# A change to a kernel

A Trainium2 kernel in raw Bass for eight cores. Each change is traced through the code before it is run; then its result is given, and at the end why.

## The inputs

From the reference program:

~~~python
D_MODEL = 1024
BATCH = 8
SEQ = 2048
DEPTH = 1
DEC_BATCH = 128
DEC_SEQ = 1
PAST_LEN = 16384
RET_HEADS = 4
RET_DK = 128
RET_DV = 256
RET_QK = RET_HEADS * RET_DK
RET_V = RET_HEADS * RET_DV
GDN_HEADS = 8
GDN_DK = 128
GDN_DV = 128
GDN_QK = GDN_HEADS * GDN_DK
GDN_V = GDN_HEADS * GDN_DV
CONV_W = 4
CONV_CH = 2 * GDN_QK + GDN_V
CHUNK = 64
N_MEM = 256
X_HEADS = 4
X_HD = D_MODEL // X_HEADS
D_FF = ((8 * D_MODEL + 3 * 256 - 1) // (3 * 256)) * 256
ROPE_BASE = 10000.0
EPS = 1e-6
IN_SIZES = (RET_QK, RET_QK, RET_V, RET_V, CONV_CH, GDN_V, GDN_HEADS, GDN_HEADS, D_MODEL, D_MODEL)
D_IN = RET_QK * 2 + RET_V * 2 + CONV_CH + GDN_V + 2 * GDN_HEADS + 2 * D_MODEL
def setup_inputs(seed: int = 0) -> dict:
    key = jax.random.key(seed)
    ks = jax.random.split(key, 40)
    f32 = jnp.float32
    L = DEPTH
    def nrm(k, shape, scale):
        return jax.random.normal(k, shape, f32) * scale
    def gain(k, shape):
        return 1.0 + 0.01 * jax.random.normal(k, shape, f32)
    dt = jnp.exp(jax.random.uniform(ks[0], (L, GDN_HEADS), f32, math.log(1e-3), math.log(1e-1)))
    dt_bias = dt + jnp.log(-jnp.expm1(-dt))
    a_log = jnp.log(jax.random.uniform(ks[1], (L, GDN_HEADS), f32, 1.0, 16.0))
    return {
        'x_prompt': nrm(ks[2], (BATCH, SEQ, D_MODEL), 1.0),
        'x_sample': nrm(ks[3], (DEC_BATCH, DEC_SEQ, D_MODEL), 1.0),
        'state_ret': nrm(ks[4], (L, DEC_BATCH, RET_HEADS, RET_DK, RET_DV), 0.1),
        'state_gdn': nrm(ks[5], (L, DEC_BATCH, GDN_HEADS, GDN_DK, GDN_DV), 0.1),
        'state_conv': nrm(ks[6], (L, DEC_BATCH, CONV_W - 1, CONV_CH), 1.0),
        'cache_mem_k': nrm(ks[7], (L, DEC_BATCH, N_MEM, X_HEADS, X_HD), 1.0),
        'cache_mem_v': nrm(ks[8], (L, DEC_BATCH, N_MEM, X_HEADS, X_HD), 1.0),
        'mem_prompt': nrm(ks[9], (BATCH, N_MEM, D_MODEL), 1.0),
        'norm_mix_g': gain(ks[10], (L, D_MODEL)),
        'w_in': nrm(ks[11], (L, D_MODEL, D_IN), D_MODEL ** -0.5),
        'ret_gn_g': gain(ks[12], (L, RET_V)),
        'w_branch_a': nrm(ks[13], (L, RET_V, D_MODEL), RET_V ** -0.5),
        'gdn_conv_w': nrm(ks[14], (L, CONV_W, CONV_CH), CONV_W ** -0.5),
        'gdn_a_log': a_log,
        'gdn_dt_bias': dt_bias,
        'gdn_norm_g': gain(ks[15], (L, GDN_DV)),
        'w_branch_b': nrm(ks[16], (L, GDN_V, D_MODEL), GDN_V ** -0.5),
        'w_out': nrm(ks[17], (L, D_MODEL, D_MODEL), D_MODEL ** -0.5),
        'norm_x_g': gain(ks[18], (L, D_MODEL)),
        'mem_norm_g': gain(ks[19], (L, D_MODEL)),
        'w_xq': nrm(ks[20], (L, D_MODEL, D_MODEL), D_MODEL ** -0.5),
        'w_xk': nrm(ks[21], (L, D_MODEL, D_MODEL), D_MODEL ** -0.5),
        'w_xv': nrm(ks[22], (L, D_MODEL, D_MODEL), D_MODEL ** -0.5),
        'w_xo': nrm(ks[23], (L, D_MODEL, D_MODEL), D_MODEL ** -0.5),
        'norm_ffn_g': gain(ks[24], (L, D_MODEL)),
        'w_gate': nrm(ks[25], (L, D_MODEL, D_FF), D_MODEL ** -0.5),
        'w_up': nrm(ks[26], (L, D_MODEL, D_FF), D_MODEL ** -0.5),
        'w_down': nrm(ks[27], (L, D_FF, D_MODEL), D_FF ** -0.5),
        'norm_final_g': gain(ks[28], (D_MODEL,)),
    }
~~~

## The kernel

This version passes the check below. Parts that the changes do not touch are left out, as marked.

~~~python
from contextlib import ExitStack
import math
import numpy as np
import concourse.bass as bass
import concourse.mybir as mybir
from concourse.bass_utils import run_bass_kernel_spmd
F32 = mybir.dt.float32
BF16 = mybir.dt.bfloat16
AF = mybir.ActivationFunctionType
ALU = mybir.AluOpType
AXX = mybir.AxisListType.X
NCORES = 8
# ... lines 13 to 16 left out
RH, RDK, RDV = 4, 128, 256
# ... lines 18 to 25 left out
NT = TB // 128
# ... lines 27 to 36 left out
    blk = lambda b: (idx[:, None] // b) == (idx[None, :] // b)
# ... lines 38 to 66 left out
WC = 256
NQ = 1024 // WC
CPT = WC // 128
# ... lines 70 to 112 left out
    def to(self, name, key, by=1):
        stage = STAGE.get(name, name)
        self.total[stage] = self.total.get(stage, 0) + by
        assert (name, key) not in self.values, (name, key)
        self.values[name, key] = self.total[stage]
        return self.sem(name), by
# ... lines 119 to 126 left out
    def bank(self, key):
        return self.noted("bank", key)
# ... lines 129 to 133 left out
    def wait_ge(self, name, key):
        v, stage = self.book.value(name, key), STAGE.get(name, name)
        if self.seen.get(stage, 0) < v:
            self.seen[stage] = v
            self.e.wait_ge(self.book.sem(name), v)
# ... lines 139 to 141 left out
    def take(self, key, n, name, free):
        while self.ring % n or (self.spare is not None and self.ring <= self.spare < self.ring + n):
            self.ring = (self.ring + 1) % 8
        b = self.ring
        for i in range(b, b + n):
            if i in self.held:
                self.wait_ge(*self.held[i])
            self.held[i] = (name, free)
        self.ring = (b + n) % 8
        self.book.note("bank", key, b)
        return b
def merge(*gens):
    gens = list(gens)
    while gens:
        for g in list(gens):
            try:
# ... lines 158 to 163 stand in the diff
        for i, g in enumerate(list(gens)):
            try:
                next(g)
            except StopIteration:
                gens.remove(g)
            if i == 0:
                next(fill, None)
        next(fill, None)
def weight_plan():
    full = lambda W: [(W, 0, 8, h * WC, WC) for h in range(NQ)]
    proj = [("w_in", 0, 8, c0, n) for _, c0, n, _ in PROJ_TILES]
# ... lines 175 to 177 left out
    post = full("w_out") + full("w_xq") + full("w_xo")
    for c0, n in FF_TILES:
        post += [("w_gate", 0, 8, c0, n), ("w_up", 0, 8, c0, n)]
    for h in range(NQ):
        post += [("w_down", r0, nk, h * WC, WC) for r0, nk in DOWN_PARTS]
    plan = full("w_xk") + full("w_xv") + full("w_xk") + proj + [("ph", n, 0, 0, 0) for n in range(1)] + branch
    for _ in range(NBLK - 1):
        plan += proj + post + branch
    return plan + post, len(proj), len(branch), len(post)
# ... lines 187 to 193 stand in the diff
    di = lambda name, shape: nc.dram_tensor(name, list(shape), F32, kind="ExternalInput").ap()
    do = lambda name, shape: nc.dram_tensor(name, list(shape), F32, kind="ExternalOutput").ap()
    xp = di("xp", [SEQ, D]); memp = di("memp", [NMEM, D])
    xs = di("xs", [NS, D]); sret = di("sret", [NS, RH, RDK, RDV]); sgdn = di("sgdn", [NS, GH, GDK, GDV])
    sconv = di("sconv", [NS, 3, CONV_CH]); cmk = di("cmk", [NS, NMEM, D]); cmv = di("cmv", [NS, NMEM, D])
# ... lines 199 to 211 left out
    with ExitStack() as es:
        K = Book(nc, es, first)
        space = [es, ""]
        sbt = lambda name, shape, dt=BF16: space[0].enter_context(nc.sbuf_tensor(name + space[1], list(shape), dt))
        PS = es.enter_context(nc.psum_tensor("PS", [128, 4096], F32))
        PSB = PS[:, :].bitcast(BF16)
        pb = lambda b, n=512, off=0: PS[:, b * 512 + off: b * 512 + off + n]
        pbb = lambda b, n=1024, off=0: PSB[:, b * 1024 + off: b * 1024 + off + n]
        h3 = lambda ap, i=128: ap.rearrange("p (h i) -> p h i", i=i)
# ... lines 221 to 235 left out
        for i, key in enumerate(plan):
# ... lines 237 to 240 left out
        for key, i in first_use.items():
# ... lines 242 to 306 left out
        def dve_norm_rows(E, P, n, xt):
            E.wait_ge("norm_sq", (n, P.nt - 1))
            E.e.tensor_scalar(out=P.sscol[0:P.tw, 0:P.nt], in0=P.sscol[0:P.tw, 0:P.nt], scalar1=1.0 / D, scalar2=EPS, op0=ALU.mult, op1=ALU.add).then_inc(*K.to("norm_ms", n))
# ... lines 310 to 312 left out
        def dve_norm_cols(E, P, n, gcol, dst, free):
            if free is not None:
                E.wait_ge(*free)
            for t in range(P.nt):
# ... lines 317 to 319 left out
                E.e.tensor_tensor(out=o, in0=pbb(b).rearrange("p (k i) -> p k i", i=128)[:, :, 0:P.tw],
                                  in1=gcol[:, 0:8].unsqueeze(2).to_broadcast([128, 8, P.tw]), op=ALU.mult).then_inc(*K.to("norm_T", (n, t)))
# ... lines 322 to 356 left out
        CINB = [sbt(f"CIN{i}", [128, 4 * (3 + TB)], F32) for i in range(2)]
        D1, GBm = [t[:, 0:1024] for t in CINB]
        CIN = [CINB[i // 4][:, (i % 4) * (3 + TB):(i % 4 + 1) * (3 + TB)] for i in range(8)]
        CEDGE = [t[:, :].rearrange("p (c t) -> p c t", t=3 + TB) for t in CINB]
        OG = sbt("OG", [128, 8 * TB], F32)
# ... lines 362 to 375 left out
        gsmT = [GS[:, t * 64:(t + 1) * 64] for t in range(NT)]
        GS3 = GS[:, :].rearrange("p (t c) -> p t c", c=64)
        N0 = [sbt(f"N0_{g}", [128, 512]) for g in range(2)]; N0T = [sbt(f"N0T_{g}", [128, 512]) for g in range(2)]
        WA = [sbt(f"WA_{g}", [128, 1024]) for g in range(2)]; WB = [sbt(f"WB_{g}", [128, 1024]) for g in range(2)]
# ... lines 380 to 388 stand in the diff
        RNS = [D1, GBm]
        wav = [WA[g][:, :].rearrange("p (h a i) -> p h a i", a=2, i=128) for g in range(2)]
        wbv = [WB[g][:, :].rearrange("p (h a i) -> p h a i", a=2, i=128) for g in range(2)]
        OR = ORX[:, 0:8 * TB]
# ... lines 393 to 402 left out
        tau_before = lambda blk, tau: (blk, tau - 1) if tau else (blk - 1, NT - 1)
        h4 = lambda ap: ap.rearrange("p (h a i) -> p h a i", a=2, i=128)
# ... lines 405 to 472 left out
        def act_sproj(E, kind, ncols, o):
            if kind in PJ_KINDS:
                key = pj_key(kind, o)
                E.wait_ge("mm", key)
                E.e.activation(out=pj_dst(kind, o, ncols), in_=pb(K.bank(key), ncols)[0:NS, :], func=AF.Copy).then_inc(*K.to("pj", key))
# ... lines 478 to 484 left out
        def dve_srope(E, kind, dst, scale):
# ... lines 486 to 495 left out
            for hf in range(2):
                E.wait_ge("s_rope", (kind, hf, 2))
                E.e.tensor_tensor(out=dst[hf], in0=dst[hf], in1=T1s[hf], op=ALU.add).then_inc(*K.to("s_rope", (kind, hf, 3)))
# ... lines 499 to 502 left out
        def dve_sprep(E):
            E.wait_ge("pj", pj_key("ba", 0))
            E.e.tensor_scalar(out=gs[:, 0:8], in0=BAs[:, 0:8], scalar1=-1.0, scalar2=None, op0=ALU.mult).then_inc(*K.to("s_dt", 0))
            E.e.tensor_tensor(out=gs[:, 8:16], in0=BAs[:, 8:16], in1=dtb_bc[0:NS, :], op=ALU.add).then_inc(*K.to("s_dt", 1))
# ... lines 507 to 553 left out
        def dve_sv(E):
# ... lines 555 to 559 left out
            for n in range(2):
                sl = slice(n * 512, (n + 1) * 512)
# ... lines 562 to 567 left out
        def act_sprep(E):
# ... lines 569 to 592 left out
            E.e.activation(out=EGB, in_=pb(K.bank("egb"), 128), func=AF.Copy).then_inc(*K.to("s_egb", 0))
            E.wait_ge("s_tr", "kTr")
            E.e.activation(out=kTr, in_=pb(K.bank(("st", "kTr")), 64), func=AF.Copy).then_inc(*K.to("s_fm", "kTr"))
# ... lines 596 to 665 left out
        def pe_smix(E):
            for s in range(NS + 1):
                b = s - 1
                if b >= 0:
                    E.wait_ge("s_srb", b); E.wait_ge("s_fm", "qTr")
                    bb = E.take(("sbo", b), 1, "s_or", b)
# ... lines 672 to 685 left out
                if b < NS:
                    E.wait_ge("s_v3", 3); E.wait_ge("s_bv3", 3); E.wait_ge("s_split", ("bv", 1, 4))
                    ba = E.take(("sra", b), 2, "s_sr", (b, RH - 1))
# ... lines 689 to 693 left out
                    for h in range(GH):
                        o = PS[:, bk * 512 + h * 128: bk * 512 + (h + 1) * 128]
                        E.e.matmul(o, lhsT=kTs[:, h * NS + b:h * NS + b + 1].to_broadcast([128, 128]), rhs=SGin[b % 3][:, h * 128:(h + 1) * 128], start=True, stop=False)
# ... lines 697 to 700 left out
        def dve_smix(E):
            for s in range(NS + 1):
                yield
                yield
                b = s
                if b < NS:
                    S, ba = SRin[b % 3], K.bank(("sra", b))
                    E.wait_ge("s_a", b); E.wait_ge("s_srp", (b, RH - 1)); E.wait_ge("s_fm", "kTr")
                    for h in range(RH):
# ... lines 710 to 716 stand in the diff
                    for h in range(GH):
# ... lines 718 to 723 stand in the diff
                b = s - 1
                if b >= 0:
                    E.wait_ge("s_sg", (b, GH - 1))
                    if b == 0:
# ... lines 728 to 730 left out
                    E.e.activation(out=SGob, in_=SGin[b % 3], func=AF.Copy).then_inc(*K.to("s_sgb", b))
                    E.wait_ge("s_b", b)
                    E.e.activation(out=hb(OR_s[:, :])[:, :, b], in_=pb(K.bank(("sbo", b)), 8), func=AF.Copy).then_inc(*K.to("s_or", b))
                yield
                if b >= 0:
                    E.wait_ge("s_o", b)
                    E.e.activation(out=hb(OG_s[:, :])[:, :, b], in_=pb(K.bank(("sgo", b)), 8), func=AF.Copy).then_inc(*K.to("s_og", b))
                b = s
                if b < NS:
                    S = SRin[b % 3]
                    E.wait_ge(f"s_ret_in{b % 3}", b)
                    for h in range(RH):
                        sl = slice(h * 256, (h + 1) * 256)
                        E.e.activation(out=S[:, sl], in_=S[:, sl], func=AF.Copy, scale=float(_GAM[h])).then_inc(*K.to("s_srp", (b, h)))
                yield
                if b < NS:
                    S = SGin[b % 3]
                    E.wait_ge("s_k", b)
                    for h in range(GH):
                        sl = slice(h * 128, (h + 1) * 128)
                        E.e.activation(out=S[:, sl], in_=S[:, sl], func=AF.Copy, scale=EGB[:, b * 8 + h:b * 8 + h + 1]).then_inc(*K.to("s_sgp", (b, h)))
                yield
                if b < NS:
# ... lines 754 to 758 left out
                    E.e.activation(out=SRob, in_=SRin[b % 3], func=AF.Copy).then_inc(*K.to("s_srb", b))
                yield
        def act_snorm(E):
            E.wait_ge("s_og", NS - 1); E.wait_ge("s_or", NS - 1); E.wait_ge("mm", (SB, "gb", 7))
            E.e.activation(out=Q.MRG[:, :], in_=OG_s[:, :], func=AF.Square).then_inc(*K.to("rn_sq", SB))
            E.e.activation(out=Q.ORg[:, :], in_=OR_s[:, :], func=AF.Copy).then_inc(*K.to("gn_b", SB))
# ... lines 765 to 772 left out
            E.e.activation(out=OG_s[:, 0:64], in_=pb(b, 64, 128), func=AF.Copy).then_inc(*K.to("gn_mu", SB))
# ... lines 774 to 790 left out
        def dve_snorm(E):
# ... lines 792 to 800 left out
            E.e.scalar_tensor_tensor(out=var, in0=var, scalar=-1.0, in1=pb(K.bank("snorm"), 64, 192), op0=ALU.mult, op1=ALU.add).then_inc(*K.to("gn_var", SB))
# ... lines 802 to 808 left out
            E.e.tensor_tensor(out=hb(OR_s[:, :]), in0=hb(OR_s[:, :]), in1=ggn_c[:, 0:8].unsqueeze(2).to_broadcast([128, 8, NS]), op=ALU.mult).then_inc(*K.to("gn_o", (SB, 2)))
# ... lines 810 to 836 left out
        def act_sxattn(E, b):
# ... lines 838 to 840 left out
            for n in range(4):
                E.e.activation(out=Vcb[:, n * 512:(n + 1) * 512], in_=Vc[n], func=AF.Copy).then_inc(*K.to("s_vcb", (b, n)))
# ... lines 843 to 902 left out
        mo = [OG[:, i * WC:(i + 1) * WC] for i in range(4)]
# ... lines 904 to 1189 left out
        def pe_ret(E, blk):
            for tau in range(NT):
# ... lines 1192 to 1204 left out
                for hp in range(2):
# ... lines 1206 to 1208 left out
                    if (blk, tau) != (0, 0):
                        E.wait_ge("ret_sb", (tau_before(blk, tau), 1))
# ... lines 1211 to 1229 left out
        def dve_ret(E, blk):
            for tau in range(NT):
# ... lines 1232 to 1234 left out
                if key != (0, 0):
                    E.wait_ge("ret_omm", (tau_before(*key), 1))
# ... lines 1237 to 1239 left out
                if key != (0, 0):
                    E.wait_ge("ret_smm", (tau_before(*key), 1))
# ... lines 1242 to 1245 left out
                for hp in range(2):
                    yield
                    E.wait_ge("ret_smm", (key, hp))
                    if key != (0, 0):
                        E.wait_ge("ret_sb", (tau_before(*key), hp))
                    for hh in range(2):
                        h = hp * 2 + hh
                        E.e.scalar_tensor_tensor(out=SR[:, h * RDV:(h + 1) * RDV], in0=SR[:, h * RDV:(h + 1) * RDV], scalar=float(_GAM[h] ** 128),
                                                 in1=pb(K.bank(("rs", key, hp)), 256, hh * 256), op0=ALU.mult, op1=ALU.add).then_inc(*K.to("ret_s", (key, hp, hh)))
            yield
        def act_ret(E, blk):
            for tau in range(NT):
# ... lines 1258 to 1260 left out
                for hp in range(2):
# ... lines 1262 to 1270 left out
                    E.e.activation(out=dst, in_=o, func=AF.Copy).then_inc(*K.to("ret_of", (key, hp)))
                    E.e.activation(out=cols(OGg), in_=o, func=AF.Copy).then_inc(*K.to("ret_ob", (key, hp)))
                    E.e.activation(out=cols(ORg), in_=o, func=AF.Square).then_inc(*K.to("ret_o", (key, hp)))
                for hp in range(2):
# ... lines 1275 to 1277 left out
                    E.e.activation(out=SRb[:, hp * 512:(hp + 1) * 512], in_=SR[:, hp * 512:(hp + 1) * 512], func=AF.Copy).then_inc(*K.to("ret_sb", (key, hp)))
            yield
        def dve_setup(E, blk, tau):
            gsm, key, c0 = gsmT[tau], (blk, tau), tau * 128
            before = tau_before(blk, tau) if key != (0, 0) else None
            E.wait_ge("sm_nc", blk)
            if before:
                E.wait_ge("n0", (before, 1))
            if tau == 0 and blk:
                E.wait_ge("rn_o", (blk - 1, 1))
            E.e.tensor_tensor(out=h3(GBm[:, :]), in0=tri_f[:, :].unsqueeze(1).to_broadcast([128, 8, 128]),
                              in1=gsm[:, 8:16].unsqueeze(2).to_broadcast([128, 8, 128]), op=ALU.mult).then_inc(*K.to("su_g2", key))
            yield
            E.wait_ge("su_egc", key)
            if before:
                E.wait_ge("ptg", (before, 1))
            b = K.bank(("su", key))
            E.e.tensor_tensor(out=h3(D1[:, :]), in0=h3(PS[:, b * 512: b * 512 + 1024]), in1=mincl[:, :].unsqueeze(1).to_broadcast([128, 8, 128]),
                              op=ALU.add).then_inc(*K.to("su_dm", key))
            yield
            E.wait_ge("l2_n", (blk, 0))
            if blk or tau > 1:
                bb, bt = divmod(blk * NT + tau - 2, NT)
                E.wait_ge("rec_mm", ((bb, bt), 1))
# ... lines 1302 to 1306 left out
            E.e.scalar_tensor_tensor(out=h3(GBm[:, :]), in0=h3(D1[:, :]), scalar=-1.0, in1=gsm[:, 0:8].unsqueeze(2).to_broadcast([128, 8, 128]),
# ... lines 1308 to 1310 left out
        def pe_setup(E, blk, tau):
# ... lines 1312 to 1317 left out
            yield
            yield
            yield
            yield
# ... lines 1322 to 1328 stand in the diff
            E.e.activation(out=GBm, in_=PS[:, b * 512: b * 512 + 1024], func=AF.Exp).then_inc(*K.to("su_egc", key))
            yield
            E.wait_ge("su_dm", key)
            for h in range(GH):
                E.e.activation(out=D1[:, h * 128:(h + 1) * 128], in_=D1[:, h * 128:(h + 1) * 128], func=AF.Exp,
                               bias=gsm[:, 16 + h:17 + h]).then_inc(*K.to("su_ex", key if h == GH - 1 else (key, h)))
            yield
# ... lines 1336 to 1346 stand in the diff
            E.wait_ge("l2_n", (blk, 0)); E.wait_ge("l2_n", (blk, 8)); E.wait_ge("qkv", (blk, 23))
            bk = E.take(("kk", key), 1, "n0", key); bqk = E.take(("qk", key), 1, "ptg", key); bt = E.take(("kt", key), 1, "vtg", key)
            for hh in range(4):
                h = g * 4 + hh
                ks = GK[:, h * TB + c0: h * TB + c0 + 128]
                E.e.matmul(pb(bk, 128, hh * 128), lhsT=ks, rhs=ks, start=True, stop=True)
                E.e.matmul(pb(bqk, 128, hh * 128), lhsT=ks, rhs=GQ[:, h * TB + c0: h * TB + c0 + 128], start=True, stop=True)
                E.e.transpose(pbb(bt, 128, hh * 128), ks, ident_b[:])
                ins = E.e.transpose(pbb(bt, 128, 512 + hh * 128), GV[:, h * TB + c0: h * TB + c0 + 128], ident_b[:])
# ... lines 1356 to 1359 left out
            for hh in range(4):
                ins = E.e.transpose(pbb(b, 128, hh * 128), N0[g][:, hh * 128:(hh + 1) * 128], ident_b[:])
            ins.then_inc(*K.to("n0t_mm", key))
            for l in range(4):
                yield
                if l == 0:
                    E.wait_ge("wa", (key, 1)); E.wait_ge("wb", (key, 1))
                else:
                    E.wait_ge("lv_cb", (key, l - 1))
# ... lines 1369 to 1381 stand in the diff
                yield
                if l == 0:
                    E.wait_ge("lv_a", (key, 3)); E.wait_ge("lv_b", (key, 3)); E.wait_ge("mo", (key, 2))
                else:
                    E.wait_ge("x_a", (key, l - 1)); E.wait_ge("x_b", (key, l - 1))
                b1 = E.take(("v1", key, l), 1, "v1", (key, l))
                b2 = None if last else E.take(("v2", key, l), 1, "v2", (key, l))
                for hh in range(4):
                    ins = E.e.matmul(pb(b1, 128, hh * 128), lhsT=MO[g][l][:, hh * 128:(hh + 1) * 128], rhs=WA[g][:, hh * 256 + 128: hh * 256 + 256], start=True, stop=True)
                    if not last:
                        ins = E.e.matmul(pb(b2, 128, hh * 128), lhsT=MOT[g][l][:, hh * 128:(hh + 1) * 128], rhs=WB[g][:, hh * 256 + 128: hh * 256 + 256], start=True, stop=True)
# ... lines 1393 to 1395 left out
                if not last:
                    E.wait_ge("v2", (key, l))
                b3 = E.take(("x1", key, l), 1, "ttf" if last else "x_a", key if last else (key, l))
                b4 = None if last else E.take(("x2", key, l), 1, "x_b", (key, l))
                for hh in range(4):
                    ins = E.e.matmul(pb(b3, 128, hh * 128), lhsT=WB[g][:, hh * 256 + 128: hh * 256 + 256], rhs=V1s[g][:, hh * 128:(hh + 1) * 128], start=True, stop=True)
                    if not last:
                        ins = E.e.matmul(pb(b4, 128, hh * 128), lhsT=WA[g][:, hh * 256 + 128: hh * 256 + 256], rhs=V2s[g][:, hh * 128:(hh + 1) * 128], start=True, stop=True)
                ins.then_inc(*K.to("x_mm", (key, l)))
        def dve_chain(E, blk, tau, g):
            key = ((blk, tau), g)
            gsm, sl = gsmT[tau], slice(g * 512, (g + 1) * 512)
            before = (tau_before(blk, tau), g) if (blk, tau) != (0, 0) else None
            m16b = m16[:, :].unsqueeze(1).to_broadcast([128, 4, 128])
            idb4 = ident_b[:, :].unsqueeze(1).to_broadcast([128, 4, 128])
            yield
# ... lines 1412 to 1421 stand in the diff
            E.e.tensor_tensor(out=wav[g][:, :, 0, :], in0=h3(N0[g][:, :]), in1=m16b, op=ALU.mult).then_inc(*K.to("wa", (key, 0)))
            E.wait_ge("wa", (key, 0))
            E.e.tensor_tensor(out=wav[g][:, :, 1, :], in0=wav[g][:, :, 0, :], in1=idb4, op=ALU.add).then_inc(*K.to("wa", (key, 1)))
            E.wait_ge("n0t", key)
            E.e.tensor_tensor(out=wbv[g][:, :, 0, :], in0=h3(N0T[g][:, :]), in1=m16b, op=ALU.mult).then_inc(*K.to("wb", (key, 0)))
            E.wait_ge("wb", (key, 0))
            E.e.tensor_tensor(out=wbv[g][:, :, 1, :], in0=wbv[g][:, :, 0, :], in1=idb4, op=ALU.add).then_inc(*K.to("wb", (key, 1)))
            for l in range(4):
                yield
                if l == 0:
                    if before:
                        E.wait_ge("v_mm", (before, 2))
                    for m in range(3):
                        mk = moff[:, m * 128:(m + 1) * 128].unsqueeze(1).to_broadcast([128, 4, 128])
                        if m < 2:
# ... lines 1437 to 1447 stand in the diff
                E.wait_ge("x_mm", (key, l))
                if l == 2:
                    if before:
                        E.wait_ge("vn_mm", before)
                    E.e.tensor_tensor(out=h3(TTf[:, sl]), in0=wav[g][:, :, 1, :], in1=h3(pb(K.bank(("x1", key, l)))), op=ALU.subtract).then_inc(*K.to("ttf", key))
                else:
                    E.e.tensor_tensor(out=wav[g][:, :, 1, :], in0=wav[g][:, :, 1, :], in1=h3(pb(K.bank(("x1", key, l)))), op=ALU.subtract).then_inc(*K.to("x_a", (key, l)))
                    E.e.tensor_tensor(out=wbv[g][:, :, 1, :], in0=wbv[g][:, :, 1, :], in1=h3(pb(K.bank(("x2", key, l)))), op=ALU.subtract).then_inc(*K.to("x_b", (key, l)))
        def act_chain(E, blk, tau, g):
            key, sl = ((blk, tau), g), slice(g * 512, (g + 1) * 512)
# ... lines 1458 to 1466 stand in the diff
                E.wait_ge("mo", (before, 2))
            E.e.activation(out=N0T[g][:, :], in_=pbb(K.bank(("nt", key)), 512), func=AF.Copy).then_inc(*K.to("n0t", key))
            for l in range(4):
# ... lines 1470 to 1486 stand in the diff
                E.e.activation(out=V1s[g][:, :], in_=pb(K.bank(("v1", key, l))), func=AF.Copy).then_inc(*K.to("v1", (key, l)))
                if l < 2:
                    E.e.activation(out=V2s[g][:, :], in_=pb(K.bank(("v2", key, l))), func=AF.Copy).then_inc(*K.to("v2", (key, l)))
                yield
        def pe_rec(E, blk, tau, g):
            c0, key, QTd = tau * 128, ((blk, tau), g), QTdT[tau % 2]
            yield
            if (blk, tau) != (0, 0):
                E.wait_ge("sgb", (tau_before(blk, tau), g))
            b = E.take(("ks", key), 1, "rt0", key)
            for hh in range(4):
                h = g * 4 + hh
                ins = E.e.matmul(pb(b, 128, hh * 128), lhsT=GK[:, h * TB + c0: h * TB + c0 + 128], rhs=SGb[:, h * 128:(h + 1) * 128], start=True, stop=True)
            ins.then_inc(*K.to("ks_mm", key))
            yield
            E.wait_ge("ttf", key); E.wait_ge("rtl", key)
            b = E.take(("vn", key), 1, "vnw", key)
            for hh in range(4):
                h = g * 4 + hh
                ins = E.e.matmul(pb(b, 128, hh * 128), lhsT=TTf[:, h * 128:(h + 1) * 128], rhs=rtl[:, h * 128:(h + 1) * 128], start=True, stop=True)
            ins.then_inc(*K.to("vn_mm", key))
            yield
            E.wait_ge("vnw", key); E.wait_ge("qtd", (blk, tau))
            b3 = E.take(("go", key), 1, "og", key); b4 = E.take(("gs", key), 1, "sgu", key)
            for hh in range(4):
# ... lines 1512 to 1519 stand in the diff
            yield
            E.wait_ge("ks_mm", key)
# ... lines 1522 to 1528 stand in the diff
                              op=ALU.mult).then_inc(*K.to("vnw", key))
            yield
            if (blk, tau) != (0, 0):
                E.wait_ge("sgb", (tau_before(blk, tau), g))
            E.wait_ge("su_gl", (blk, tau))
            E.e.tensor_tensor(out=h3(SG[:, sl]), in0=h3(SG[:, sl]), in1=gsm[:, 40 + g * 4:44 + g * 4].unsqueeze(2).to_broadcast([128, 4, 128]),
                              op=ALU.mult).then_inc(*K.to("sgm", key))
            E.wait_ge("rec_mm", key); E.wait_ge("sgm", key)
            E.e.tensor_tensor(out=SG[:, sl], in0=SG[:, sl], in1=pb(K.bank(("gs", key))), op=ALU.add).then_inc(*K.to("sgu", key))
        def act_rec(E, blk, tau, g):
            key, sl = ((blk, tau), g), slice(g * 512, (g + 1) * 512)
            yield
            yield
            yield
            dst = OG[:, g * 4 * TB:(g + 1) * 4 * TB].rearrange("p (h t) -> p h t", t=TB)[:, :, tau * 128:(tau + 1) * 128]
            E.wait_ge("rec_mm", key); E.wait_ge("l2_n", (blk, 8))
            E.e.activation(out=dst, in_=pb(K.bank(("go", key))).rearrange("p (h t) -> p h t", t=128), func=AF.Copy).then_inc(*K.to("og", key))
# ... lines 1546 to 1556 stand in the diff
            for hf in range(2):
                E.wait_ge("og", ((blk, NT - 1), hf)); E.wait_ge("gn_mm", (blk, 1))
                E.e.activation(out=OGg[:, hf * 1024:(hf + 1) * 1024], in_=OG[:, hf * 1024:(hf + 1) * 1024], func=AF.Square).then_inc(*K.to("rn_sq", (blk, hf)))
            for hf in range(2):
                b = K.bank(("rn", blk, hf))
                E.wait_ge("rn_mm", (blk, hf)); E.wait_ge("gn_o", (blk, 1, 1))
                E.e.activation(out=RNS[hf], in_=PS[:, b * 512: b * 512 + 1024], func=AF.Ln, scale=1.0 / GDV, bias=epsc[:, 1:2]).then_inc(*K.to("rn_ln", (blk, hf)))
# ... lines 1564 to 1567 left out
        def pe_rn(E, blk):
            for hf in range(2):
                E.wait_ge("rn_sq", (blk, hf))
                b = E.take(("rn", blk, hf), 2, "rn_ln", (blk, hf))
                for h in range(4):
                    ins = E.e.matmul(PS[:, b * 512 + h * TB: b * 512 + (h + 1) * TB], lhsT=ones_b[:], rhs=OGg[:, (hf * 4 + h) * TB:(hf * 4 + h + 1) * TB], start=True, stop=True)
# ... lines 1574 to 1576 left out
        def dve_rn(E, blk):
            yield
            for hf in range(2):
                sl = slice(hf * 1024, (hf + 1) * 1024)
                E.wait_ge("rn_rs", (blk, hf))
                E.e.scalar_tensor_tensor(out=RNS[hf], in0=OG[:, sl], scalar=ggdn_c[:, 0:1], in1=RNS[hf], op0=ALU.mult, op1=ALU.mult).then_inc(*K.to("rn_b", (blk, hf)))
                E.wait_ge("rn_b", (blk, hf)); E.wait_ge("gate", (blk, "z", 7))
                E.e.tensor_tensor(out=OGg[:, sl], in0=RNS[hf], in1=Z[:, sl], op=ALU.mult).then_inc(*K.to("rn_o", (blk, hf)))
# ... lines 1585 to 1602 left out
        def act_gn(E, blk):
            for _ in range(GN_TURN):
                yield
            for hf in range(2):
                key = (blk, hf)
                E.wait_ge("gn_mm", key)
                if hf == 0:
                    E.wait_ge("n0", ((blk, NT - 1), 1)); E.wait_ge("ptg", ((blk, NT - 1), 1)); E.wait_ge("ktg", ((blk, NT - 1), 1))
                E.e.activation(out=D1[:, hf * 512:(hf + 1) * 512], in_=pb(K.bank(("gm", key))), func=AF.Copy).then_inc(*K.to("gn_mu", key))
# ... lines 1612 to 1619 left out
        def dve_gn(E, blk):
            for _ in range(GN_TURN):
                yield
            for hf in range(2):
# ... lines 1624 to 1628 left out
                E.e.tensor_tensor(out=var, in0=D1[:, hf * 512:(hf + 1) * 512], in1=D1[:, hf * 512:(hf + 1) * 512], op=ALU.mult).then_inc(*K.to("gn_m2", key))
                E.wait_ge("gn_m2", key)
                E.e.scalar_tensor_tensor(out=var, in0=var, scalar=-1.0, in1=pb(K.bank(("gq", key))), op0=ALU.mult, op1=ALU.add).then_inc(*K.to("gn_var", key))
# ... lines 1632 to 1638 left out
        def dve_gn_apply(E, blk, hf):
# ... lines 1640 to 1643 left out
            E.e.tensor_tensor(out=or4, in0=or4, in1=rep(D1), op=ALU.subtract).then_inc(*K.to("gn_o", (blk, hf, 0)))
# ... lines 1645 to 1707 left out
        def pe_branches(E, P, blk, R=None):
# ... lines 1709 to 1723 left out
        def dve_branches(E, P, blk, R=None):
# ... lines 1725 to 1746 left out
        def pe_post(E, P, blk, RX=None, RF=None):
# ... lines 1748 to 1759 left out
            for h in range(NQ):
                i, t = pe_w(E)
                for j in range(CPT):
                    last = j == CPT - 1
# ... lines 1764 to 1780 left out
            for c0, ncols in FF_TILES:
                ig, tg = pe_w(E)
                iu, tu = pe_w(E)
                for j in range(ncols // 128):
                    last = j == ncols // 128 - 1
# ... lines 1786 to 1796 left out
        def pe_rows(E, P, blk, what, src, R):
            srcs = {"MF": lambda T: T.MF, "OX": lambda T: T.OX}[src]
            for h in range(NQ):
                i, t = pe_w(E)
                for tau in range(P.nt):
                    last = tau == P.nt - 1
# ... lines 1803 to 1824 left out
        def act_post(E, P, blk, RX=None, RF=None):
# ... lines 1826 to 1891 left out
        def dve_post(E, P, blk, RX=None, RF=None):
# ... lines 1893 to 1943 left out
        def pe_all(E):
# ... lines 1945 to 1949 left out
            for blk in range(NBLK):
                pe_proj(E, blk)
                post = pe_post(E, P, blk - 1, *rides(blk - 1)) if blk else pe_smix(E)
# ... lines 1953 to 1959 left out
        def act_all(E):
# ... lines 1961 to 1964 left out
            for blk in range(NBLK):
                act_proj(E, blk)
                post = act_post(E, P, blk - 1, *rides(blk - 1)) if blk else act_smix(E)
# ... lines 1968 to 1973 left out
        def dve_all(E):
# ... lines 1975 to 1978 left out
            for blk in range(NBLK):
                dve_proj(E, blk)
                post = dve_post(E, P, blk - 1, *rides(blk - 1)) if blk else dve_smix(E)
# ... lines 1982 to 2066 left out
        with nc.Block() as block:
            @block.tensor
            def _(e):
                run("pe", e, pe_all)
            @block.scalar
            def _(e):
                run("act", e, act_all)
            @block.vector
            def _(e):
                run("dve", e, dve_all)
            @block.gpsimd
            def _(e):
                run("pool", e, pool_all)
            @block.sync
            def _(e):
# ... lines 2082 to 2085 left out
def _prep_inputs(inputs):
# ... lines 2087 to 2097 left out
    for c in range(NCORES):
        m = dict(common)
        sl = slice(c * NS, (c + 1) * NS)
# ... lines 2101 to 2120 left out
~~~

## The check

Each version is built for the chip and then run in the instruction-level simulator with its race detector on. The run must end, and the outputs must be finite and agree with the reference within bounds. A version can fail by a data race, a semaphore race, a deadlock, NaN or inf, wrong values, a read of memory that it has not written, or a refusal by the build. The simulator fills memory that was never written with NaN and refuses most reads of bytes that still belong to an earlier tile.

## Change 1, to the kernel above

~~~diff
--- before.py
+++ after.py
@@ -158,6 +158,10 @@
                 next(g)
             except StopIteration:
                 gens.remove(g)
+def behind(n, gen):
+    for _ in range(n):
+        yield
+    yield from gen
 def merge_with(fill, *gens):
     gens = list(gens)
     while gens:
@@ -187,7 +191,7 @@
 def build_program():
     first = None
     for _ in range(2):
-        nc = bass.Bass("TRN2", target_bir_lowering=False)
+        nc = bass.Bass("TRN2", target_bir_lowering=False, dynamic_dma_scratch_size=8192)
         first = write_program(nc, first)
     return nc
 def write_program(nc, first):
@@ -380,9 +384,10 @@
         MO = [[sbt(f"MO{l}_{g}", [128, 512]) for l in range(3)] for g in range(2)]
         MOT = [[sbt(f"MOT{l}_{g}", [128, 512]) for l in range(2)] for g in range(2)]
         V1s, V2s = N0, N0T
-        TTf = sbt("TTf", [128, 1024]); PTg = sbt("PTg", [128, 1024])
+        TTf = sbt("TTf", [128, 1024]); PTgT = [sbt(f"PTg{i}", [128, 1024]) for i in range(2)]
         QTdT = [sbt(f"QTd{i}", [128, 1024]) for i in range(2)]
-        KtG = sbt("KtG", [128, 1024]); VtG = sbt("VtG", [128, 1024])
+        KtGT = [sbt(f"KtG{i}", [128, 1024]) for i in range(2)]; VtGT = [sbt(f"VtG{i}", [128, 1024]) for i in range(2)]
+        PTg, KtG, VtG = PTgT[0], KtGT[0], VtGT[0]
         rtl = sbt("rtl", [128, 1024]); vnw = sbt("vnw", [128, 1024])
         PTr = sbt("PTr", [128, 512]); KtR = sbt("KtR", [128, 512])
         tmpb = [PTr[:, 0:TB], PTr[:, TB:2 * TB], KtR[:, 0:TB], KtR[:, TB:2 * TB]]
@@ -710,7 +715,6 @@
                         sl = slice(h * 256, (h + 1) * 256)
                         E.e.scalar_tensor_tensor(out=S[:, sl], in0=PS[:, ba * 512 + h * 256: ba * 512 + (h + 1) * 256], scalar=kTr[:, h * NS + b:h * NS + b + 1], in1=S[:, sl],
                                                  op0=ALU.mult, op1=ALU.add).then_inc(*K.to("s_sr", (b, h)))
-                yield
                 if b < NS:
                     S, bk = SGin[b % 3], K.bank(("sgk", b))
                     E.wait_ge("s_k", b); E.wait_ge("s_sgp", (b, GH - 1))
@@ -718,6 +722,7 @@
                         sl = slice(h * 128, (h + 1) * 128)
                         E.e.scalar_tensor_tensor(out=S[:, sl], in0=PS[:, bk * 512 + h * 128: bk * 512 + (h + 1) * 128], scalar=kTg[:, h * NS + b:h * NS + b + 1], in1=S[:, sl],
                                                  op0=ALU.mult, op1=ALU.add).then_inc(*K.to("s_sg", (b, h)))
+                yield
                 yield
         def act_smix(E):
             for s in range(NS + 1):
@@ -1322,7 +1327,6 @@
             yield
         def act_setup(E, blk, tau):
             gsm, key = gsmT[tau], (blk, tau)
-            before = tau_before(blk, tau) if key != (0, 0) else None
             b = K.bank(("su", key))
             yield
             E.wait_ge("su_mm", key)
@@ -1336,11 +1340,14 @@
             E.wait_ge("su_ex", key)
             E.e.activation(out=gsm[:, 32:40], in_=h3(D1[:, :])[:, :, 127], func=AF.Copy).then_inc(*K.to("su_kd", key))
             yield
-            if before:
-                E.wait_ge("sgm", (before, 1))
+            if blk:
+                E.wait_ge("sgm", ((blk - 1, tau), 1))
             E.e.activation(out=gsm[:, 40:48], in_=h3(GBm[:, :])[:, :, 127], func=AF.Copy).then_inc(*K.to("su_gl", key))
             yield
             yield
+        def lv_half(key, l, a):
+            b = K.bank(key) * 512
+            return h4(PS[:, b:b + 1024])[:, :, a, :] if l in (1, 2) else h3(PS[:, b:b + 512])
         def pe_chain(E, blk, tau, g):
             c0, key = tau * 128, ((blk, tau), g)
             yield
@@ -1369,13 +1376,14 @@
                     if l > 1:
                         E.wait_ge("lv_b", (key, l - 1))
                 lo, hi = ((0, 128), (0, 256), (0, 256), (128, 256))[l]
-                ba = E.take(("la", key, l), 2, "lv_ca" if l < 3 else "lv_a", (key, l))
-                bb = E.take(("lb", key, l), 2, "lv_cb" if l < 3 else "lv_b", (key, l))
+                n = hi - lo
+                ba = E.take(("la", key, l), n // 128, "lv_ca" if l < 3 else "lv_a", (key, l))
+                bb = E.take(("lb", key, l), n // 128, "lv_cb" if l < 3 else "lv_b", (key, l))
                 for hh in range(4):
                     wa = WA[g][:, hh * 256: hh * 256 + 256]
                     wb = WB[g][:, hh * 256: hh * 256 + 256]
-                    E.e.matmul(PS[:, ba * 512 + hh * 256 + lo: ba * 512 + hh * 256 + hi], lhsT=wb[:, 0:128], rhs=wa[:, lo:hi], start=True, stop=True)
-                    ins = E.e.matmul(PS[:, bb * 512 + hh * 256 + lo: bb * 512 + hh * 256 + hi], lhsT=wa[:, 0:128], rhs=wb[:, lo:hi], start=True, stop=True)
+                    E.e.matmul(PS[:, ba * 512 + hh * n: ba * 512 + (hh + 1) * n], lhsT=wb[:, 0:128], rhs=wa[:, lo:hi], start=True, stop=True)
+                    ins = E.e.matmul(PS[:, bb * 512 + hh * n: bb * 512 + (hh + 1) * n], lhsT=wa[:, 0:128], rhs=wb[:, lo:hi], start=True, stop=True)
                 ins.then_inc(*K.to("lv_mm", (key, l)))
             for l in range(3):
                 last = l == 2
@@ -1412,10 +1420,12 @@
             E.wait_ge("kk_mm", key)
             E.wait_ge("su_gb", (blk, tau)); E.wait_ge("su_kd", (blk, tau))
             if before:
-                E.wait_ge("mo", (before, 2)); E.wait_ge("rec_mm", before)
+                E.wait_ge("mo", (before, 2))
+            if blk:
+                E.wait_ge("rec_mm", ((blk - 1, tau), g))
             E.e.tensor_tensor(out=N0[g][:, :], in0=pb(K.bank(("kk", key))), in1=GBm[:, sl], op=ALU.mult).then_inc(*K.to("n0", key))
-            E.e.tensor_tensor(out=PTg[:, sl], in0=pb(K.bank(("qk", key))), in1=D1[:, sl], op=ALU.mult).then_inc(*K.to("ptg", key))
-            E.e.tensor_tensor(out=h3(KtG[:, sl]), in0=h3(pbb(K.bank(("kt", key)), 512)), in1=gsm[:, 32 + g * 4:36 + g * 4].unsqueeze(2).to_broadcast([128, 4, 128]),
+            E.e.tensor_tensor(out=PTgT[tau][:, sl], in0=pb(K.bank(("qk", key))), in1=D1[:, sl], op=ALU.mult).then_inc(*K.to("ptg", key))
+            E.e.tensor_tensor(out=h3(KtGT[tau][:, sl]), in0=h3(pbb(K.bank(("kt", key)), 512)), in1=gsm[:, 32 + g * 4:36 + g * 4].unsqueeze(2).to_broadcast([128, 4, 128]),
                               op=ALU.mult).then_inc(*K.to("ktg", key))
             yield
             E.wait_ge("n0", key)
@@ -1437,11 +1447,10 @@
                             E.e.tensor_tensor(out=h3(MOT[g][m][:, :]), in0=h3(N0[g][:, :]), in1=mk, op=ALU.mult).then_inc(*K.to("mo", (key, m, "t")))
                         E.e.tensor_tensor(out=h3(MO[g][m][:, :]), in0=h3(N0T[g][:, :]), in1=mk, op=ALU.mult).then_inc(*K.to("mo", (key, m)))
                     continue
-                pva = h4(PS[:, K.bank(("la", key, l)) * 512: K.bank(("la", key, l)) * 512 + 1024])
-                pvb = h4(PS[:, K.bank(("lb", key, l)) * 512: K.bank(("lb", key, l)) * 512 + 1024])
+                pva, pvb = lv_half(("la", key, l), l, 1), lv_half(("lb", key, l), l, 1)
                 E.wait_ge("lv_mm", (key, l))
-                E.e.tensor_tensor(out=wav[g][:, :, 1, :], in0=pva[:, :, 1, :], in1=wav[g][:, :, 1, :], op=ALU.add).then_inc(*K.to("lv_a", (key, l)))
-                E.e.tensor_tensor(out=wbv[g][:, :, 1, :], in0=pvb[:, :, 1, :], in1=wbv[g][:, :, 1, :], op=ALU.add).then_inc(*K.to("lv_b", (key, l)))
+                E.e.tensor_tensor(out=wav[g][:, :, 1, :], in0=pva, in1=wav[g][:, :, 1, :], op=ALU.add).then_inc(*K.to("lv_a", (key, l)))
+                E.e.tensor_tensor(out=wbv[g][:, :, 1, :], in0=pvb, in1=wbv[g][:, :, 1, :], op=ALU.add).then_inc(*K.to("lv_b", (key, l)))
             for l in range(3):
                 yield
                 yield
@@ -1458,9 +1467,9 @@
             before = (tau_before(blk, tau), g) if (blk, tau) != (0, 0) else None
             yield
             E.wait_ge("ktg", key)
-            if before:
-                E.wait_ge("rtl", before)
-            E.e.activation(out=VtG[:, sl], in_=pbb(K.bank(("kt", key)), 512, 512), func=AF.Copy).then_inc(*K.to("vtg", key))
+            if blk:
+                E.wait_ge("rtl", ((blk - 1, tau), g))
+            E.e.activation(out=VtGT[tau][:, sl], in_=pbb(K.bank(("kt", key)), 512, 512), func=AF.Copy).then_inc(*K.to("vtg", key))
             yield
             E.wait_ge("n0t_mm", key)
             if before:
@@ -1470,17 +1479,16 @@
                 yield
                 if l == 3:
                     continue
-                pva = h4(PS[:, K.bank(("la", key, l)) * 512: K.bank(("la", key, l)) * 512 + 1024])
-                pvb = h4(PS[:, K.bank(("lb", key, l)) * 512: K.bank(("lb", key, l)) * 512 + 1024])
+                pva, pvb = lv_half(("la", key, l), l, 0), lv_half(("lb", key, l), l, 0)
                 E.wait_ge("lv_mm", (key, l))
                 if l:
                     E.wait_ge("lv_a", (key, l))
                 else:
                     E.wait_ge("wa", (key, 1)); E.wait_ge("wb", (key, 1))
-                E.e.activation(out=wav[g][:, :, 0, :], in_=pva[:, :, 0, :], func=AF.Copy).then_inc(*K.to("lv_ca", (key, l)))
+                E.e.activation(out=wav[g][:, :, 0, :], in_=pva, func=AF.Copy).then_inc(*K.to("lv_ca", (key, l)))
                 if l:
                     E.wait_ge("lv_b", (key, l))
-                E.e.activation(out=wbv[g][:, :, 0, :], in_=pvb[:, :, 0, :], func=AF.Copy).then_inc(*K.to("lv_cb", (key, l)))
+                E.e.activation(out=wbv[g][:, :, 0, :], in_=pvb, func=AF.Copy).then_inc(*K.to("lv_cb", (key, l)))
             for l in range(3):
                 yield
                 E.wait_ge("v_mm", (key, l))
@@ -1512,8 +1520,8 @@
                 h = g * 4 + hh
                 o = pb(b3, 128, hh * 128)
                 E.e.matmul(o, lhsT=SGb[:, h * 128:(h + 1) * 128], rhs=QTd[:, h * 128:(h + 1) * 128], start=True, stop=False)
-                E.e.matmul(o, lhsT=vnw[:, h * 128:(h + 1) * 128], rhs=PTg[:, h * 128:(h + 1) * 128], start=False, stop=True)
-                ins = E.e.matmul(pb(b4, 128, hh * 128), lhsT=KtG[:, h * 128:(h + 1) * 128], rhs=vnw[:, h * 128:(h + 1) * 128], start=True, stop=True)
+                E.e.matmul(o, lhsT=vnw[:, h * 128:(h + 1) * 128], rhs=PTgT[tau][:, h * 128:(h + 1) * 128], start=False, stop=True)
+                ins = E.e.matmul(pb(b4, 128, hh * 128), lhsT=KtGT[tau][:, h * 128:(h + 1) * 128], rhs=vnw[:, h * 128:(h + 1) * 128], start=True, stop=True)
             ins.then_inc(*K.to("rec_mm", key))
         def dve_rec(E, blk, tau, g):
             key, gsm, sl = ((blk, tau), g), gsmT[tau], slice(g * 512, (g + 1) * 512)
@@ -1522,7 +1530,7 @@
             E.e.tensor_tensor(out=h3(rtl[:, sl]), in0=h3(pb(K.bank(("ks", key)))), in1=gsm[:, 24 + g * 4:28 + g * 4].unsqueeze(2).to_broadcast([128, 4, 128]),
                               op=ALU.mult).then_inc(*K.to("rt0", key))
             E.wait_ge("rt0", key); E.wait_ge("vtg", key)
-            E.e.tensor_tensor(out=rtl[:, sl], in0=rtl[:, sl], in1=VtG[:, sl], op=ALU.add).then_inc(*K.to("rtl", key))
+            E.e.tensor_tensor(out=rtl[:, sl], in0=rtl[:, sl], in1=VtGT[tau][:, sl], op=ALU.add).then_inc(*K.to("rtl", key))
             yield
             E.wait_ge("vn_mm", key)
             E.e.tensor_tensor(out=h3(vnw[:, sl]), in0=h3(pb(K.bank(("vn", key)))), in1=gsm[:, g * 4:g * 4 + 4].unsqueeze(2).to_broadcast([128, 4, 128]),
@@ -1546,11 +1554,11 @@
             E.wait_ge("sgu", key)
             E.e.activation(out=SGb[:, sl], in_=SG[:, sl], func=AF.Copy).then_inc(*K.to("sgb", key))
         def mixers(E, blk, ret, setup, chain, rec, gn, rn, post, snorm):
-            r = ret(E, blk)
+            r, last = ret(E, blk), NT - 1
             merge_with(post, setup(E, blk, 0), *([snorm(E)] if blk == S_NORM else []))
-            for tau in range(NT):
-                merge_with(post, chain(E, blk, tau, 0), chain(E, blk, tau, 1), r, *([gn(E, blk)] if tau == NT - 1 else []))
-                merge_with(post, *([setup(E, blk, tau + 1)] if tau + 1 < NT else []), rec(E, blk, tau, 0), rec(E, blk, tau, 1))
+            merge_with(post, chain(E, blk, 0, 0), chain(E, blk, 0, 1), r, behind(2, setup(E, blk, last)))
+            merge_with(post, chain(E, blk, last, 0), chain(E, blk, last, 1), behind(1, rec(E, blk, 0, 0)), behind(1, rec(E, blk, 0, 1)), r, gn(E, blk))
+            merge_with(post, rec(E, blk, last, 0), rec(E, blk, last, 1))
             merge_with(post, r, rn(E, blk))
             merge(post)
         def act_rn(E, blk):
~~~

### Trace

1. The hunks in order.
   - `behind(n, gen)`: a helper that delays a generator by n turns.
   - `dynamic_dma_scratch_size=8192` on `bass.Bass`.
   - `PTg`, `KtG` and `VtG` become pairs `PTgT`, `KtGT`, `VtGT` of `[128, 1024]` bf16, with the old names bound to element 0.
   - `dve_smix`: the `s_sg` group moves one segment earlier, with one yield moved after it.
   - `act_setup`: `su_gl` waits on `sgm` of `(blk - 1, tau)` instead of the previous tau.
   - `lv_half`, and `pe_chain` takes `n // 128` banks for la and lb.
   - `dve_chain` and `act_chain`: waits moved to `(blk - 1, tau)`, buffers indexed by tau, PSUM views through `lv_half`.
   - `pe_rec` and `dve_rec`: the same indexing.
   - `mixers`: setup(last) rides chain 0, rec 0 rides chain last, rec last stands alone.

2. Sizes. Each new tile is 1024 × 2 = 2048 bytes per partition, three of them 6144. The scratch argument is 8192; the Trainium skill puts the descriptor carveout at 16 KiB per partition, so 8192 bytes come back, more than the growth. Whether the Pool queue needs more than 8 KiB of ring is not decided by the printed lines.

3. NT. `CINB` has 4·(3+TB) columns, and `D1` is `h3` of 1024 with hf halves of 512. `rn` uses `(hf * 4 + h) * TB` within 1024 per half, so TB = 256 and NT = 2. The unrolled `mixers` covers tau 0 and 1 exactly, and `PTgT[tau]` stays in range.

4. Do the la/lb layouts agree? At l = 0, lo, hi = 0, 128, n = 128, and one bank holds 4 × 128. ACT reads a = 0 through `h3(PS[:, b:b + 512])`; DVE has `continue` at l = 0. At l = 1 and 2, n = 256, two banks, and `h4(...)[:, :, a, :]` picks halves at stride 256. At l = 3, rhs is `wa[:, 128:256]`, n = 128, one bank, and DVE asks a = 1, which the `h3` branch ignores, giving the only half written. Shapes `[128, 4, 128]` match on each side.

5. Bank collisions. At l = 1, ACT's lv_ca waits `lv_a` before reading la, and lv_cb waits `lv_b`. While DVE reads lb, ACT may read la, which lies in other banks. At l = 0 only ACT reads. The frees `lv_ca`/`lv_cb` for l < 3 and `lv_a`/`lv_b` at l = 3 name the last reader. Every matmul is a single start/stop group, so cleared has_written bits harm no neighbour.

6. Does setup(blk, 1) overwrite GBm and D1 while chain tau 0 reads them? Chain emits n0, ptg and ktg in its segment 2. `behind(2, ...)` puts setup segment 1 in turn 3. DVE's `su_g2` waits `n0` of `(before, 1)`; `su_dm` waits `ptg` of `(before, 1)`. Both were emitted in turn 2 on DVE itself, and g = 0 precedes g = 1 in the same count. ACT's Exp into GBm waits `su_mm`, which follows `su_g2`. The overwrites are ordered.

7. The removed `sgm` wait. Its target, `gsm[:, 40:48]`, is `gsmT[tau]`, a separate slice per tau, read only by `dve_rec` of the same tau. The previous reader is therefore `(blk - 1, tau)`, which the new wait names. In blk 0 nobody has read it. `su_kd` writes `gsm[:, 32:40]`, whose last reader, ktg of `(blk - 1, tau)`, precedes the ptg behind `su_dm`.

8. The paired buffers. `PTgT[tau]` and `KtGT[tau]` are read by `pe_rec` of that tau; the next writer waits `rec_mm` of `((blk - 1, tau), g)`. `VtGT[tau]` is read by DVE at rtl; ACT's writer waits `rtl` of `((blk - 1, tau), g)`. Element 1 is written by chain last before rec last reads it, through rtl's `vtg` wait and the ktg/ptg order behind vnw. Other users of the alias names are in left-out lines.

9. Buffers still single while rec 0 rides chain last.
   - `TTf`: chain last writes it after `vn_mm` of before, which PE emits at rec segment 3, turn 4; the ttf write is near turn 13.
   - `rtl` and `vnw`: rec last comes in the next merge, after DVE has waited `vn_mm` and `rec_mm` of rec 0.
   - `N0` is also `V1s`: DVE waited `x_mm` of `(before, 2)` at ttf, so the dropped `rec_mm(before)` loses nothing there. `N0T` is written by ACT after `n0t_mm`, which follows x_mm in PE order; the skill says matmuls complete in program order.
   - `QTdT[1]`: setup waits `rec_mm` for `divmod(blk * 2 - 1, 2)` = `(blk - 1, 1)`.

10. Does gn overwrite D1 or GBm too soon? `act_gn` waits n0, ptg and ktg of `(blk, NT - 1)`, emitted in turn 2 of the same merge. `OG` for tau 0 is written by act_rec, and Square waits `og` of the last tau, a later value on that count.

11. Deadlock by program order. Every engine runs the same turn list, and the waits traced above each reach an equal or earlier turn. DVE's gb segment must follow `su_gl`, whose printed ACT segment is 5. Formerly `su_gl` itself waited `sgm` from rec segment 4, placed after setup in the turn; a gb earlier than segment 5 that waited on su_gl could not have passed. Under the shift both move by 2, so the relation survives. Gb's exact wait is in a left-out line.

12. Deadlock through the ring of eight banks. In the merge of chain last, turn 4: la and lb take 1 each for two chains, then vn takes 2. Turn 5 has la and lb at 2 each, then go and gs. Frees vnw, lv_ca, sgu and og all fall in the turn of the take or earlier, so wrapping waits reach back. `su` is taken in setup segment 2 and freed by `su_dm` in the same segment. Turn 4, where it falls, also takes four chain banks plus those of ret and the fill; formerly l = 0 alone took eight. Whether ret and smix push the ring onto `su` rests on lines left out.

13. `dve_smix`. `s_sg` now sits in segment 2, where ACT emits `s_sgp`, and ACT's own wait `s_k` sits there too. ACT's `s_sgp` needs nothing from DVE's `s_sr` group. The move frees the sgk banks earlier and keeps four yields per trip, so fill steps stay aligned. No cycle appears.

14. Weighing. No data race or wrong view was found; semaphores keep one order per name, since tau 0 still precedes tau 1 in each. The riskiest new access is the write of GBm and D1 by setup(last) beside chain 0, closed by `E.wait_ge("n0", (before, 1))` and `E.wait_ge("ptg", (before, 1))`. What remains open is a bank-ring cycle with the fill. The forecast is a pass, with deadlock the main alternative.

Verdict before the run: it passes the check (chance of passing: 72 in 100).

### Result

The version passed the check. It also gave the right result on a Trainium2 chip.

## Why change 1 passed

A near version deadlocked:

~~~text
DeadlockException: Deadlock detected!
simulate(): machine quiescent with 5 timeline(s) still parked — deadlock:
  Core 0: DVE waits for an instruction of its own.
  Core 0: DVE is stuck at I-29665 (EventSemaphore, just before kernel.py:1289): chain_dve (Sem148) is 0 and must be >= 4. DVE I-29679 (TensorTensor, kernel.py:1422) would add 1, but comes 14 instructions after this wait, on the same engine; 735 more instructions would add to it.
[cut]
~~~

From that version to this one:

~~~diff
--- before.py
+++ after.py
@@ -159,4 +159,8 @@
             except StopIteration:
                 gens.remove(g)
+def behind(n, gen):
+    for _ in range(n):
+        yield
+    yield from gen
 def merge_with(fill, *gens):
     gens = list(gens)
@@ -712,5 +716,4 @@
                         E.e.scalar_tensor_tensor(out=S[:, sl], in0=PS[:, ba * 512 + h * 256: ba * 512 + (h + 1) * 256], scalar=kTr[:, h * NS + b:h * NS + b + 1], in1=S[:, sl],
                                                  op0=ALU.mult, op1=ALU.add).then_inc(*K.to("s_sr", (b, h)))
-                yield
                 if b < NS:
                     S, bk = SGin[b % 3], K.bank(("sgk", b))
@@ -720,4 +723,5 @@
                         E.e.scalar_tensor_tensor(out=S[:, sl], in0=PS[:, bk * 512 + h * 128: bk * 512 + (h + 1) * 128], scalar=kTg[:, h * NS + b:h * NS + b + 1], in1=S[:, sl],
                                                  op0=ALU.mult, op1=ALU.add).then_inc(*K.to("s_sg", (b, h)))
+                yield
                 yield
         def act_smix(E):
@@ -1553,6 +1557,6 @@
             r, last = ret(E, blk), NT - 1
             merge_with(post, setup(E, blk, 0), *([snorm(E)] if blk == S_NORM else []))
-            merge_with(post, chain(E, blk, 0, 0), chain(E, blk, 0, 1), r, setup(E, blk, last))
-            merge_with(post, chain(E, blk, last, 0), chain(E, blk, last, 1), rec(E, blk, 0, 0), rec(E, blk, 0, 1), r, gn(E, blk))
+            merge_with(post, chain(E, blk, 0, 0), chain(E, blk, 0, 1), r, behind(2, setup(E, blk, last)))
+            merge_with(post, chain(E, blk, last, 0), chain(E, blk, last, 1), behind(1, rec(E, blk, 0, 0)), behind(1, rec(E, blk, 0, 1)), r, gn(E, blk))
             merge_with(post, rec(E, blk, last, 0), rec(E, blk, last, 1))
             merge_with(post, r, rn(E, blk))
~~~

The tightest place is `dve_setup` for the last tau, now run beside chain 0. Its first segment holds `E.wait_ge("n0", (before, 1))`, and DVE itself raises `n0` in `dve_chain`, so that increment must come earlier in DVE's own stream. `dve_chain` yields once and emits n0, ptg and ktg in its second segment. `behind(2, setup(E, blk, last))` spends turns 1 and 2, so the wait is issued in turn 3, after the second segments of both chains.

The near version lists a bare `setup(E, blk, last)`. Its first segment is issued in turn 1, before either chain's second. The message says so: DVE stuck on `chain_dve` at 0, needing 4, with its own I-29679 (TensorTensor) 14 instructions later. The 4 likely counts n0, ptg and ktg of chain 0, then n0 of chain 1. The rule, from the code and the message, is that an engine's stream cannot pass a wait whose increment stands later in it.

Across blocks, the second copies of PTg, KtG and VtG are guarded by `rec_mm` and `rtl` of `(blk - 1, tau)`. The `behind(1, ...)` on rec and the moved yield in `dve_smix` are not isolated by the message; what each alone prevents is not run.

The trace in hindsight. The forecast was right, and step 6 decided it: `behind(2, ...)` puts "setup segment 1 in turn 3", after n0 and ptg "emitted in turn 2 on DVE itself". It read this mainly as protection of GBm and D1; the near version shows the same order also prevents a self-wait. The recounts hold: ttf in turn 13, vn in turn 4, eight banks formerly at l = 0, 6144 bytes. One label slips: step 13 puts `s_sg` and `s_sgp` in segment 2, but two yields of the trip precede each, so in the count of the other steps that is segment 3; that the two share a segment is right. 

Step 11 on gb's wait, and step 12 on `su`, ret and the fill, rested on left-out lines; so did step 6's claim that su_mm follows su_g2. The pass settles the ring and descriptor-scratch doubts for the simulator, and the stated chip run gave right results too.

To carry over. When a generator is moved to run beside another on one engine, count turns to check that each wait on that engine's own increment is issued after the instruction that raises it.
